# A change to a kernel

A Trainium2 kernel in raw Bass. Each change is traced through the code before it is run; then its result is given, and at the end why.

## The inputs

From the reference program:

~~~python
D_MODEL = 1024
BATCH = 1
SEQ = 512
DEPTH = 1
CHUNK = 64
ROPE_THETA = 10000.0
EPS = 1e-6
RET_HEADS = 4
RET_DK = 64
RET_DV = 128
SWA_Q_HEADS = 8
SWA_KV_HEADS = 2
SWA_HD = 64
SWA_WINDOW = 128
SWA_WINDOW_CHUNKS = SWA_WINDOW // CHUNK
HG_HEADS = 4
HG_DK = 128
HG_DV = 128
HG_BLOCK = 16
MEM_LEN = 256
MEM_HEADS = 4
MEM_HD = 128
D_FF = 2816
CONV_W = 3
N_BRANCH = 3
BRANCH_W = 512
IN_SIZES = (RET_HEADS * RET_DK, RET_HEADS * RET_DK, RET_HEADS * RET_DV, RET_HEADS * RET_DV,
            SWA_Q_HEADS * SWA_HD, SWA_KV_HEADS * SWA_HD, SWA_KV_HEADS * SWA_HD,
            HG_HEADS * HG_DK, HG_HEADS * HG_DK, HG_HEADS * HG_DV, HG_HEADS * HG_DV,
            N_BRANCH * D_MODEL)
IN_COLS = sum(IN_SIZES)
kernel_name = "hybrid_ret_swa_hgrn2_block"
_drawn_inputs = setup_inputs
def setup_inputs(seed: int = 0) -> dict:
    key = jax.random.key(seed)
    ks = jax.random.split(key, 24)
    f32 = jnp.float32
    def w(k, shape, fan_in):
        return jax.random.normal(k, shape, f32) * (fan_in ** -0.5)
    def gain(k, shape):
        return 1.0 + 0.02 * jax.random.normal(k, shape, f32)
    positions = (jnp.arange(SEQ, dtype=jnp.int32)[None, :]
                 + CHUNK * jax.random.randint(ks[2], (BATCH, 1), 0, 64, dtype=jnp.int32))
    return {
        "x": jax.random.normal(ks[0], (BATCH, SEQ, D_MODEL), f32),
        "mem": jax.random.normal(ks[1], (BATCH, MEM_LEN, D_MODEL), f32),
        "positions": positions,
        "norm_mix_g": gain(ks[3], (DEPTH, D_MODEL)),
        "w_in": w(ks[4], (DEPTH, D_MODEL, IN_COLS), D_MODEL),
        "swa_sinks": 0.5 * jax.random.normal(ks[5], (DEPTH, SWA_Q_HEADS), f32),
        "hg_lb_logits": jax.random.normal(ks[6], (DEPTH, HG_HEADS * HG_DK), f32),
        "hg_norm_g": gain(ks[7], (DEPTH, HG_HEADS * HG_DV)),
        "w_branch": w(ks[8], (DEPTH, N_BRANCH, BRANCH_W, D_MODEL), BRANCH_W),
        "w_out": w(ks[9], (DEPTH, D_MODEL, D_MODEL), D_MODEL),
        "norm_mem_g": gain(ks[10], (DEPTH, D_MODEL)),
        "mem_norm_g": gain(ks[11], (DEPTH, D_MODEL)),
        "w_mq": w(ks[12], (DEPTH, D_MODEL, MEM_HEADS * MEM_HD), D_MODEL),
        "w_mkv": w(ks[13], (DEPTH, D_MODEL, 2 * MEM_HEADS * MEM_HD), D_MODEL),
        "w_mo": w(ks[14], (DEPTH, MEM_HEADS * MEM_HD, D_MODEL), MEM_HEADS * MEM_HD),
        "norm_ffn_g": gain(ks[15], (DEPTH, D_MODEL)),
        "w_up": w(ks[16], (DEPTH, D_MODEL, 2 * D_FF), D_MODEL),
        "conv_w": w(ks[17], (DEPTH, CONV_W, 2 * D_FF), CONV_W),
        "conv_b": 0.01 * jax.random.normal(ks[18], (DEPTH, 2 * D_FF), f32),
        "w_down": w(ks[19], (DEPTH, D_FF, D_MODEL), D_FF),
        "final_norm_g": gain(ks[20], (D_MODEL,)),
    }
def setup_inputs(seed=0):
    import zlib
    import numpy as np
    out = dict(_drawn_inputs(seed))
    spreads = {}
    factors = {'norm_mix_g': 3.476,
     'swa_sinks': 64.0,
     'hg_norm_g': 8.0,
     'norm_mem_g': 8.0,
     'mem_norm_g': 8.0,
     'norm_ffn_g': 13.243,
     'conv_b': 26.127,
     'final_norm_g': 8.663}
    for name, (base, spread) in spreads.items():
        noise = np.random.default_rng([zlib.crc32(name.encode()), seed]).standard_normal(out[name].shape)
        drawn = base * np.exp(spread * noise) if base else spread * noise
        out[name] = __import__('jax').numpy.asarray(drawn.astype(out[name].dtype))
    for name, factor in factors.items():
        out[name] = (out[name] * factor).astype(out[name].dtype)
    return out
~~~

## The kernel

This version passes the check below. Parts that the changes do not touch are left out, as marked.

~~~python
from contextlib import ExitStack
import numpy as np
import concourse.bass as bass
from concourse import mybir
ALU = mybir.AluOpType
ACT = mybir.ActivationFunctionType
F32 = mybir.dt.float32
F32R = mybir.dt.float32r
I32 = mybir.dt.int32
U32 = mybir.dt.uint32
AX_X = mybir.AxisListType.X
P = 128
D = 1024
S = 512
KD = D // P
NT = S // P
EPS = 1e-6
L = 64
BR = 512
KB = BR // P
# ... lines 21 to 28 left out
C_HQ, C_HF, C_HI, C_HO = 2304, 2816, 3328, 3840
C_GATE = 4352
PAIRS = [C_HF, C_HF + 256, C_HQ, C_HQ + 256, C_HI, C_HI + 256, C_HO, C_HO + 256,
# ... lines 32 to 46 left out
K_ID = 0
K_MASK = K_ID + P
K_DECAY = K_MASK + 4 * P
K_INV = K_DECAY + H * S
# ... lines 51 to 64 left out
class Slot:
    def __init__(self, c, i=None, per=0):
        self.c, self.i, self.per = c, i, per
        self.s = c % 2
    def __add__(self, k):
        return Slot(self.c + k, self.i, self.per)
    def n(self, k=0):
        return self.c + k if self.i is None else self.i * self.per + (self.c + k)
    def loads(self):
        c = 32 * (self.c // 2 + self.s)
        return c if self.i is None else self.i * (16 * self.per) + c
class Order:
    def __init__(self, eng, own):
        self.eng, self.own, self.count, self.i, self.per = eng, own, {}, None, {}
    def sig(self, ins, sem=None):
        sem = self.own if sem is None else sem
# ... lines 81 to 83 left out
    def settle(self):
        n = self.count[self.last.name]
        per = self.per.get(self.last.name, 0)
        self.eng.wait_ge(self.last, n if self.i is None or not per else self.i * per + n)
# ... lines 88 to 95 left out
def hybrid_layer(nc, x, mem, positions, norm_mix_g, w_in, swa_sinks, hg_lb_logits, hg_norm_g, w_branch,
# ... lines 97 to 99 left out
    with ctx:
        KIB = 1024
# ... lines 102 to 108 left out
        H_AT = base[0]
        hH = fixed("hH", [P, KD, S], F32R)
        hL = fixed("hL", [P, KD, S], F32R)
        raw = [fixed(f"raw{s}", [P, 2048]) for s in range(2)]
        wH = [fixed(f"wH{s}", [P, 2048], F32R) for s in range(2)]
        wL = [fixed(f"wL{s}", [P, 2048], F32R) for s in range(2)]
        ident = fixed("ident", [P, P])
# ... lines 116 to 122 left out
        A = U0 + 16 * KIB
        U = [U0, U0 + 8 * KIB] + [A + 8 * KIB * i for i in range(6)]
        U_AT = A + 48 * KIB
        U_R = U_AT + 20 * KIB
# ... lines 127 to 136 left out
        T = U_C + 18 * KIB
# ... lines 138 to 150 left out
        invf = at("invf", T + 1632, [P, 32])
# ... lines 152 to 154 left out
        xtok = at("xtok", U_R, [P, NT, D])
        junk = at("junk", U[0], [P, D])
        rows_conv = at("rows_conv", U[2], [2 * KF, 4, P])
        rows_gain = at("rows_gain", U[2] + 2 * KIB, [KD, 5, P])
        rows_hg = at("rows_hg", U[2] + 5 * KIB, [H, 2, P])
        rows_pos = at("rows_pos", U[2] + 6 * KIB, [NT, P], I32)
        rows_posf = at("rows_posf", U[2] + 6 * KIB + 512, [NT, P])
        posf = at("posf", U[3] + 32, [P, NT])
        ang = at("ang", U[3] + 1024, [P, NT, 32])
# ... lines 164 to 234 left out
        B = A + 77 * KIB
# ... lines 236 to 245 left out
        junk2 = at("junk2", B + 16 * KIB, [P, S])
        ostat = at("ostat", B + 18 * KIB, [P, NT, 8])
# ... lines 248 to 259 left out
        def res_half(t, half):
            return res[:, :, t, 4 * half:4 * half + 4, :].rearrange("p c k j -> p k c j")
        def as_res(row):
            return row.rearrange("p (k c j) -> p k c j", c=4, j=32)
        otok = at("otok", H_AT, [P, NT, D])
        gainF = at("gainF", H_AT + 24 * KIB, [P, D])
        m1 = at("m1", A + 77 * KIB, [P, 2, S])
        uv = at("uv", A + 77 * KIB + 4160, [P, 2, S])
        uu = at("uu", H_AT + 28 * KIB, [P, 2, S])
        g11 = at("g11", H_AT + 16 * KIB, [P, S])
        ps = ctx.enter_context(nc.psum_tensor("ps", [P, 8, S], F32))
        def sems(names):
            return [ctx.enter_context(nc.semaphore(name)) for name in names.split()]
        raw_in = sems("raw_in0 raw_in1")
        x_in = sems("x_in0 x_in1 x_in2 x_in3 x_in4 x_in5 x_in6 x_in7")
        ident_in, const_in, par_in, mem_in, x2_in, out_done = sems(
            "ident_in const_in par_in mem_in x2_in out_done")
        mix_in, mix_T, mix_par, pos_in, inv_in, pos_f, pos_T = sems("mix_in mix_T mix_par pos_in inv_in pos_f pos_T")
        hi_ready, lo_ready, first_done, slot_done, taken = sems("hi_ready lo_ready first_done slot_done taken")
        first_in = sems("first_in0 first_in1 first_in2")
        first_half, half_ready = sems("first_half half_ready")
# ... lines 281 to 307 left out
        d_seed = sems("d_seed")[0]
        d_hi, d_lo, d_done = sems("d_hi d_lo d_done")
        d_sum, d_m1, d_out = sems("d_sum d_m1 d_out")
# ... lines 311 to 321 stand in the diff
            def load(n, *pieces):
                if n.c >= 2:
                    sp.wait_ge(lo_ready, n.n(-1))
                for dst, src in pieces:
                    sp.dma_start(dst, src).then_inc(raw_in[n.s], 16)
            def load_pair(n, w, c0):
                v = raw[n.s][:, :].rearrange("p (k c) -> p k c", k=KD)
                load(n, *((v[:, k:k + 4, :], w[:, k:k + 4, bass.ds(c0, 256)]) for k in (0, 4)))
# ... lines 330 to 342 left out
            def load_down(i):
                n = Slot(N_DN + i)
                if i < 2:
                    sp.wait_ge(lo_ready, n.n(-1))
# ... lines 347 to 351 left out
                sp.dma_start(raw[n.s][:, 0:S], w_down[0, rows, 0:S]).then_inc(raw_in[n.s], 16)
                sp.dma_start(raw[n.s][:, S:4 * S], t123[rows].rearrange("p q c -> p (q c)")).then_inc(raw_in[n.s], 16)
            def load_late(m):
                p, (i, k) = m // NG, GROUPS[m % NG]
                s, half = place(m)
                sp.wait_ge(d_lo, lows(m - 4) if m >= 4 else 3 * (NP - 2 + s) + 2 + half)
                rows = slice(P * i, P * (i + k))
                low = slice(FF // 2 + P * i, FF // 2 + P * (i + k))
                src = (t4[rows, :], w_down[0, low, 0:S], w_down[0, low, S:D])[p]
# ... lines 361 to 384 stand in the diff
            sp.dma_start(rows_gain[:, 4, :], final_norm_g.rearrange("(k p) -> k p", p=P)).then_inc(par_in, 16)
            sp.dma_start(rows_hg[:, 0, :], hg_norm_g[0].rearrange("(k p) -> k p", p=P)).then_inc(par_in, 16)
            sp.dma_start(rows_hg[:, 1, :], hg_lb_logits[0].rearrange("(k p) -> k p", p=P)).then_inc(par_in, 16)
# ... lines 388 to 394 stand in the diff
                         consts[:, K_DECAY:K_DECAY + H * S].rearrange("p (h t) -> p h t", h=H)[:, :, 0:P]
                         ).then_inc(const_in, 16)
            for r in range(2):
                for v in range(2):
                    c = K_DECAY + S * (2 * v + r) + 1
                    sp.dma_start(qdec[L * r:L * r + L, v, :],
                                 consts[0, c:c + P].partition_broadcast(L)).then_inc(const_in, 16)
# ... lines 402 to 406 left out
            def swaps(dst, src, sem):
                for b in range(4):
                    o = 32 * (b ^ 1)
                    sp.dma_start(dst[32 * b:32 * b + 32], src[o:o + 32]).then_inc(sem, 16)
# ... lines 411 to 418 left out
            for c in range(N_G0, N_LINE):
# ... lines 420 to 426 left out
                if c == N_G0 + 8:
                    sp.wait_ge(ya_ready, 1)
                    sp.dma_start(memtok[:, :, :], mem[0].rearrange("(t p) d -> p t d", p=P)).then_inc(mem_in, 16)
            sp.wait_ge(slot_done, N_G1)
            sp.dma_start(xtok2[:, :, :], xsrc).then_inc(x2_in, 16)
            def moves(dst, src, tiles, sem):
                for m in tiles:
                    a, c = m // 4, m % 4
                    sp.dma_start(dst[32 * c:32 * c + 32, a], src[32 * a:32 * a + 32, c]).then_inc(sem, 16)
# ... lines 436 to 462 left out
            for i in range(TURN + 1, TURN + 5):
                for k in range(2):
                    load_up(Slot(N_UP + 2 * i + k), i + NP * k)
                    sp.wait_ge(turned, 6 + KD)
                    for m in range(2 * (2 * (i - TURN - 1) + k), 2 * (2 * (i - TURN - 1) + k) + 2):
                        a, c = m // 4, m % 4
                        sp.dma_start(res[32 * a:32 * a + 32, c], tblk[32 * c:32 * c + 32, a]).then_inc(x2_in, 16)
# ... lines 470 to 474 left out
            sp.wait_ge(slot_done, N_DN)
            sp.dma_start(gainF[:, :], final_norm_g.partition_broadcast(P)).then_inc(g_row, 16)
# ... lines 477 to 481 left out
            for i, t in enumerate((2, 3, 0)):
                sp.wait_ge(o_fin, i + 1)
                sp.dma_start(osrc[:, t, :], otok[:, t, :]).then_inc(out_done, 16)
            sp.wait_ge(o_fin, 4)
            sp.dma_start(osrc[:, 1, S:D], otok[:, 1, S:D]).then_inc(out_done, 16)
            sp.wait_ge(out_done, 16 * 5)
        @block.gpsimd
        def _(pool):
            for i in range(NT):
                pool.memset(hatt[:, i], 0.0).then_inc(att_zero, 1)
            def weight_sums(r):
# ... lines 493 to 497 left out
                if r < NP:
                    a, b = rows(r)
                    pool.dma_start(t123[a, 1, :], w_down[0, a, 0:S]).then_inc(t_sum, 16)
                    pool.dma_start(t123[a, 2, :], w_down[0, a, S:D]).then_inc(t_sum, 16)
                    pool.dma_start(t123[a, 0, :], w_down[0, b, S:D]).then_inc(t_sum, 16)
                    pool.dma_start(t4[a, :], w_down[0, b, 0:S]).then_inc(t_sum, 16)
                if 0 <= r - 1 < NP:
                    a, b = rows(r - 1)
                    pool.dma_start(t123[a, 1, :], w_down[0, a, S:D], accum_op=ALU.add).then_inc(t_sum, 16)
                    pool.dma_start(t123[a, 2, :], w_down[0, b, S:D], accum_op=ALU.add).then_inc(t_sum, 16)
# ... lines 508 to 513 left out
            for r in range(8):
                pool.wait_ge(slot_done, 3 + r)
# ... lines 516 to 521 left out
            for r in range(8, NP + 3):
                pool.wait_ge(slot_done, N_G0 + r - 7)
                weight_sums(r)
            for k in range(2 * KD):
                pool.wait_ge(x_sq, k + 1)
                if k % KD == 0:
                    if k:
                        pool.wait_ge(n_ms, 1)
                    pool.tensor_copy(ssqT[:, :], sqr[:, :]).then_inc(x_acc, 1)
                else:
                    pool.wait_ge(x_acc, k)
                    pool.tensor_tensor(ssqT[:, :], ssqT[:, :], sqr[:, :], ALU.add).then_inc(x_acc, 1)
            pool.wait_ge(g_row, 16)
            pool.wait_ge(d_out, 9)
            pool.tensor_tensor(g11[:, :], otok[:, 1, 0:S], gainF[:, 0:S], ALU.mult).then_inc(d_gain, 1)
        @block.tensor
        def _(pe):
            def product(out_ap, terms, done=None, start=True, stop=True, ready=None, first=1):
                for k, (lh, ll, rh, rl) in enumerate(terms):
                    if ready is not None:
                        pe.wait_ge(ready, first + k)
                    for m, (a, b) in enumerate(((lh, rh), (lh, rl), (ll, rh))):
                        last = pe.matmul(out_ap, a, b, start=start and k + m == 0,
                                         stop=stop and m == 2 and k == len(terms) - 1)
                if done is not None:
                    last.then_inc(done, 1)
                return last
            def enter(n, banks=True):
                pe.wait_ge(lo_ready, n.n(1))
# ... lines 551 to 555 left out
            def tile_product(n, c, kt, cols, k0, k1, xh, xl, done, xk0=0, width=S, ready=None, first=1):
                vh, vl = weights(n, kt, cols)
                b = 2 * n.s + c
                cc = P * c if cols > P else 0
# ... lines 560 to 566 left out
            def half_V(n, k0):
                enter(n)
                vh, vl = weights(n, KD // 2, BR)
# ... lines 570 to 576 left out
            def mem_V(n, xh, xl):
                enter(n)
                vh, vl = weights(n, KD, 256)
# ... lines 580 to 584 left out
            def transposes(blocks, done):
                for out_ap, in_ap in blocks:
                    k = in_ap.shape[0]
                    last = pe.transpose(out_ap, in_ap, ident[0:k, 0:k])
                last.then_inc(done, 1)
            def rows_of(cols, bank, done):
# ... lines 591 to 593 left out
                last.then_inc(done, 1)
            def column_sums(groups, bank, done):
# ... lines 596 to 599 left out
                last.then_inc(done, 1)
            def row_sums(a, bank, done):
                pe.matmul(ps[:, bank, :], ones[:, 0:1].to_broadcast([P, P]), a, start=True, stop=True).then_inc(done, 1)
            def x_tile(t, k):
                return pe.transpose(ps[:, 4 + k % 4, P * t:P * t + P], xtok[:, t, P * k:P * k + P], ident[:, :])
# ... lines 605 to 631 stand in the diff
                          for i in range(4)]
                blocks += [(ps[:, 7, R_GAIN + KD * i:R_GAIN + KD * (i + 1)], rows_gain[:, i, :])
                           for i in range(1, 5)]
                blocks += [(ps[:, 7, R_HG + H * i:R_HG + H * (i + 1)], rows_hg[:, i, :]) for i in range(2)]
                transposes(blocks, par_T)
            def levels(li, ks, banks_free):
# ... lines 638 to 731 left out
                                     sPT[0:k, w, :].rearrange("p (a t) -> p a t", a=2), start=True, stop=True)
                last.then_inc(s_o, 1)
            def job(n):
# ... lines 735 to 741 stand in the diff
                                            wide[:, i, t].rearrange("p q f -> p (q f)")) for t in range(NT)], tab_out)
                elif n == 5:
                    pe.wait_ge(par_ready, 1)
# ... lines 745 to 820 left out
                    s_values(hf)
            for c in range(N_G0):
                n = Slot(c)
# ... lines 824 to 850 stand in the diff
                if between is not None:
                    between()
                tile_product(n, 1, 12, P, KD, 12, yh, yl, slot_done, KD)
# ... lines 854 to 869 left out
            for c in range(4):
                n = Slot(N_OUT + c)
                enter(n)
                vh, vl = weights(n, KD, 256)
                def projected(e):
# ... lines 875 to 881 left out
                    last.then_inc((first_done, slot_done)[e], 1)
# ... lines 883 to 921 left out
            def mem_values(n, t):
                vh, vl = weights(n, KD, 256)
# ... lines 924 to 942 left out
            for c in range(4):
                n = Slot(N_MO + c)
                if c == 0:
                    enter(n)
                    vh, vl = weights(n, KB, 256)
# ... lines 948 to 963 left out
            def first_up(n):
                enter(n)
                vh, vl = weights(n, KD, 256)
                for ks in (range(KD - 2), range(KD - 2, KD)):
                    for e in range(2):
                        f = slice(P * e, P * e + P)
                        last = KD - 1 in ks
                        product(ps[:, 2 * n.s + e, :],
                                [(vh[:, k, f], vl[:, k, f], hH[:, k, :], hL[:, k, :]) for k in ks],
                                (first_done, slot_done)[e] if last else None, start=not last, stop=last,
                                ready=None if e else x_lo, first=KD + ks[0] + 1)
# ... lines 975 to 990 left out
            def late_product(m, t):
                p, (i, k) = m // NG, GROUPS[m % NG]
                s, half = place(m)
# ... lines 994 to 1002 left out
            for i in range(NP):
                for q, b in enumerate((4, 6, 2, 0)):
# ... lines 1005 to 1009 left out
                    if i == NP - 1:
                        last.then_inc(d_sum, 1)
                if i < NP - 1:
                    last.then_inc(d_done, 1)
            for m in range(STEPS - 3):
                if m % NG == 0:
                    pe.wait_ge(d_seed, 2 * (m // NG) + 2)
                pe.wait_ge(d_lo, lows(m))
                for t in range(2):
                    last = late_product(m, t)
                    if m % NG == NG - 1:
                        last.then_inc(d_sum, 1)
                if m % NG < NG - 1:
                    last.then_inc(d_done, 1)
            for t in range(2):
# ... lines 1025 to 1027 left out
                last.then_inc(d_sum, 1)
        @block.scalar
        def _(act):
            q = Order(act, act_step)
            def do(out_ap, in_ap, fn, sem=None, **kw):
                q.sig(act.activation(out_ap, in_ap, fn, **kw), sem)
            def hi(n, width=2048):
                act.wait_ge(raw_in[n.s], n.loads())
                if n.c >= 2:
# ... lines 1037 to 1072 stand in the diff
            do(trig[:, 0], ang[:, :, :], ACT.Sin, fn_out, scale=0.5)
            do(trig[:, 1], ang[:, :, :], ACT.Sin, fn_out)
            def job(n):
                if n == 2:
# ... lines 1077 to 1140 left out
                if n in (23, 25):
                    hf = (n - 23) // 2
                    for b in range(4):
                        act.wait_ge(s_T, 4 * hf + b + 1)
                        do(sPT[:, 4 * b:4 * b + 4, :], ps[:, 4 + b, :].rearrange("p (u t) -> p u t", u=4), ACT.Copy,
                           s_PT)
                if n in (24, 26):
                    hf = (n - 24) // 2
                    act.wait_ge(s_o, hf + 1)
                    do(ybH[:, :, 256 * hf:256 * hf + 256], ps[:, 4:6, :].rearrange("p v (a t) -> p (v a) t", a=2),
                       ACT.Copy, s_hi)
                if n == 25:
                    act.wait_ge(mem_in, 16)
                    for t in range(MT):
                        if t:
                            q.settle()
                        do(mjunk[:, :], memtok[:, t, :], ACT.Square, accum_out=memst[:, t:t + 1])
                    q.settle()
                    do(memst[:, 2:4], memst[:, 0:2], ACT.Sqrt, m_std, scale=1.0 / D, bias=eps[:, 0:1])
                    act.wait_ge(m_rs, 1)
                    for t in range(MT):
                        do(memtok[:, t, :], memtok[:, t, :], ACT.Copy, m_norm if t else None,
                           scale=memst[:, 4 + t:5 + t])
            def gate_sigmoid(n):
# ... lines 1165 to 1171 stand in the diff
                    hi(Slot(c + 2), 12 * P)
                job(c)
                if c >= N_G0 and c != 22:
                    gate_sigmoid(Slot(c))
            for c in range(N_LINE, N_G2):
                n = Slot(c)
                hi(n + 1, 12 * P)
                gate_sigmoid(n)
                if c >= N_G2 - 2:
                    act.wait_ge(mem_in, 16 + 16 * 16)
                    for k in range(4 * (c - N_G2 + 2), 4 * (c - N_G2 + 3)):
                        do(mem_row(memH, k), mT[:, :, k], ACT.Copy, m_hi, scale=par[:, G_MEMN + k:G_MEMN + k + 1])
            def mix_upper(n):
                j = n.n(-N_G2)
                act.wait_ge(mix_sum, n.n(1 - N_G2))
                do(mixH[:, bass.ds(j, 1), :], mix[:, bass.ds(j, 1), :], ACT.Copy, mix_hi)
            turns = KD // 2
            with act.Fori(0, turns) as i:
                q.enter(i, [(hi_ready, 2), (g_sig, 2), (mix_hi, 2)])
# ... lines 1191 to 1214 left out
            def keys_upper(n, h):
                for e in range(2):
                    act.wait_ge((first_done, slot_done)[e], n.n(1))
# ... lines 1218 to 1232 left out
            def a_exps(h):
# ... lines 1234 to 1236 left out
                for t in range(NT):
                    do(mP[h % 2][:, t, :], ps[:, 4 + t // 2, 256 * (t % 2):256 * (t % 2) + 256], ACT.Exp,
                       a_exp if t == NT - 1 else None, scale=scale, bias=mstat[:, 1, h, t:t + 1],
                       accum_out=mstat[:, 2, h, t:t + 1])
# ... lines 1241 to 1286 left out
            def down_upper(i):
                n = Slot(N_DN + i)
                act.wait_ge(f_sum, 4 * i + 4)
                if i == 0:
                    act.wait_ge(x2_in, 528)
# ... lines 1292 to 1294 left out
            def down_weights(i):
                n = Slot(N_DN + i)
                act.wait_ge(raw_in[n.s], n.loads())
                if i < 2:
                    act.wait_ge(slot_done, n.n(-1))
                for c in (0, D):
                    upper(i, wH[n.s][:, c:c + D], raw[n.s][:, c:c + D])
            def late_upper(m):
                p, (i, k) = m // NG, GROUPS[m % NG]
                s, half = place(m)
                if m in (2, 3):
                    act.wait_ge(d_sum, 4)
                elif m < 2:
                    act.wait_ge(d_done, NP - 1)
                elif (m - 4) % NG == NG - 1:
                    act.wait_ge(d_sum, 6 + 2 * ((m - 4) // NG))
# ... lines 1311 to 1323 left out
            with act.Fori(0, turns) as i:
                q.enter(i, [(hi_ready, 2), (f_tap[0], 2), (f_tap[1], 2), (f_silu, 2)])
                for k in range(2):
                    n = Slot(N_UP + 2 + k, i, 2)
                    ffn(n, i + (1 + NP * k), lambda: hi(n + 2))
                q.leave(turns)
            ffn(Slot(N_DN - 2), NP - 1, lambda: down_upper(0))
            down_weights(0)
            down_upper(1)
            ffn(Slot(N_DN - 1), 2 * NP - 1, lambda: down_weights(1))
# ... lines 1334 to 1342 stand in the diff
                for t in tiles:
                    do(as_res(ps[:, b + t % 2, :]), res_half(t, half), ACT.Copy, d_seed)
            for m in range(STEPS):
                late_upper(m)
                if m == 0:
                    act.wait_ge(d_sum, 1)
                    do(m1[:, :, :], ps[:, 4:6, :], ACT.Copy, d_m1)
                    act.wait_ge(d_m1, 1)
                    seeds((2, 3), 0, 4)
# ... lines 1352 to 1360 stand in the diff
                        square_of(t, 1, o_sum)
                    do(ostat[:, 0, 5:6], eps[:, 0:1], ACT.Sqrt)
                elif m == 10:
                    for t in (2, 3):
                        act.wait_ge(d_out, 4 + t)
                        square_of(t, 0, None)
                        q.settle()
                        act.wait_ge(o_inv, 2)
                        std(t, 0)
                elif m == 16:
                    for t in range(2):
# ... lines 1372 to 1379 stand in the diff
            act.wait_ge(o_inv, 8)
            act.wait_ge(d_gain, 1)
            do(otok[:, 1, 0:S], g11[:, :], ACT.Copy, o_act, scale=ostat[:, 1, 3:4])
            act.wait_ge(o_act, 1)
            act.dma_start(out[0, P:2 * P, 0:S], otok[:, 1, 0:S]).then_inc(out_done, 16)
        @block.vector
        def _(dve):
            q = Order(dve, dve_step)
            def tt(out_ap, a, b, op, sem=None):
                q.sig(dve.tensor_tensor(out_ap, a, b, op), sem)
            def ts(out_ap, a, s1, s2, op0, op1=None, sem=None):
                q.sig(dve.tensor_scalar(out_ap, a, s1, s2, op0, op1) if op1 is not None
                      else dve.tensor_scalar(out_ap, a, s1, None, op0), sem)
            def stt(out_ap, a, s, b, op0, op1, sem=None):
                q.sig(dve.scalar_tensor_tensor(out_ap, a, s, b, op0, op1), sem)
            def copy(out_ap, a, sem=None):
                q.sig(dve.tensor_copy(out_ap, a), sem)
            def lo(n, width=2048):
                dve.wait_ge(hi_ready, n.n(1))
                tt(wL[n.s][:, 0:width], raw[n.s][:, 0:width], wH[n.s][:, 0:width].bitcast(F32), ALU.subtract, lo_ready)
# ... lines 1400 to 1407 left out
            dve.wait_ge(pos_in, 16)
# ... lines 1409 to 1412 left out
            def whole_turns(dst, f):
# ... lines 1414 to 1416 left out
                ts(dst[:, :, :], dst[:, :, :], MAGIC, None, ALU.subtract)
            def take_off(dst, f, some):
                for part in some:
                    q.settle()
                    stt(ang[:, :, :], dst[:, :, :], -part * f, ang[:, :, :], ALU.mult, ALU.add)
            def turns_off(i):
# ... lines 1423 to 1459 stand in the diff
            copy(par[:, 0:G_MIX], ps[:, 7, 0:G_MIX])
            copy(par[:, G_MIX + KD:R_ALL], ps[:, 7, G_MIX + KD:R_ALL], par_ready)
            q.settle()
            logits = par[:, R_HG + H:R_HG + 2 * H]
            tt(lbt[:, 0, :], logits, logits, ALU.subtract, fn_arg)
# ... lines 1465 to 1484 left out
            def read_T(n, dst0, dst1):
                for e, (dst, ready, sem) in enumerate(((dst0, first_done, None), (dst1, slot_done, taken))):
                    dve.wait_ge(ready, n.n(1))
                    tt(dst, ps[:, 2 * n.s + e, :], rstd_row[:, :], ALU.mult, sem)
            def read_V(n, dst):
                for t in range(NT):
                    if t % 2 == 0:
                        dve.wait_ge((first_done, slot_done)[t // 2], n.n(1))
                    ts(dst[:, t, :], ps[:, t, :], rstd[:, t:t + 1], None, ALU.mult, sem=taken if t % 2 else None)
            def halves(t, size):
                return t[:, :, :].rearrange("p h (n two t) -> p (h n) two t", two=2, t=size)
            def wider(e, size, sem):
# ... lines 1497 to 1500 left out
                tt(g, g, pairs[:, :, 0:1].to_broadcast([P, n, size]), ALU.mult, sem)
# ... lines 1502 to 1521 left out
            def job(n):
# ... lines 1523 to 1526 left out
                elif n == 1:
# ... lines 1528 to 1530 left out
                    for b in range(4):
                        ts(wide[:, 0, :, b, :], whole[0][:, :, :], -2.0, 1.0, ALU.mult, ALU.add)
                        ts(wide[:, 1, :, b, :], trig[:, 1], 1.0 if b % 2 else -1.0, None, ALU.mult,
                           sem=wide_ready if b == 3 else None)
# ... lines 1535 to 1938 left out
            def late_lower(m):
                p, (i, k) = m // NG, GROUPS[m % NG]
                s, half = place(m)
# ... lines 1942 to 1983 left out
            def part(tiles, c):
                for t in tiles:
                    ts(ostat[:, t, 4:5], ostat[:, t, c:c + 1], 1.0 / D, EPS, ALU.mult, ALU.add, sem=o_inv)
            def inverse(t):
                q.sig(dve.reciprocal(ostat[:, t, 3:4], ostat[:, t, 2:3]), o_inv)
            def scaled(t, a, b, sem):
                stt(otok[:, t, a:b], otok[:, t, a:b], ostat[:, t, 3:4], gainF[:, a:b], ALU.mult, ALU.mult, sem)
            def added(t, b, src, c, op, sem):
                tt(otok[:, t, S * c:S * c + S], ps[:, b + t % 2, :], src[:, t % 2, :], op, sem)
            for m in range(STEPS):
                if m == 1:
                    dve.wait_ge(d_m1, 1)
                    dve.wait_ge(d_sum, 2)
                    tt(uu[:, :, :], m1[:, :, :], ps[:, 6:8, :], ALU.subtract, d_out)
                elif m == 2:
                    dve.wait_ge(d_sum, 3)
                    q.settle()
                    dve.wait_ge(d_out, 1)
                    tt(uv[:, :, :], uu[:, :, :], ps[:, 2:4, :], ALU.add, d_out)
                    dve.wait_ge(d_sum, 4)
                    tt(uu[:, :, :], uu[:, :, :], ps[:, 0:2, :], ALU.add, d_out)
                elif m == 3:
                    dve.wait_ge(d_out, 3)
                    tt(over(2, 1), uu[:, :, :], ps[:, 2:4, :], ALU.add, d_out)
                elif m == 7:
                    dve.wait_ge(d_out, 4)
                    dve.wait_ge(x2_in, 528)
# ... lines 2011 to 2016 stand in the diff
                        added(t, 4, uu, 0, ALU.add, d_out)
                elif m == 10:
                    dve.wait_ge(o_sum, 2)
                    part((2, 3), 1)
                elif m in (12, 13):
                    t = m - 10
                    dve.wait_ge(g_row, 16)
                    dve.wait_ge(o_sum, t + 1)
                    inverse(t)
                    q.settle()
                    scaled(t, 0, D, o_fin)
                elif m == 15:
                    for t in range(2):
                        dve.wait_ge(d_sum, 7 + t)
                        added(t, 6, m1, 0, ALU.add, d_out)
# ... lines 2032 to 2044 stand in the diff
def shape_constants():
    c = np.zeros((P, K_ALL), np.float32)
    c[:, K_ID:K_ID + P] = np.eye(P)
# ... lines 2048 to 2071 left out
~~~

## The check

Each version is built for the chip and then run in the instruction-level simulator with its race detector on. The run must end, and the outputs must be finite and agree with the reference within bounds. A version can fail by a data race, a semaphore race, a deadlock, NaN or inf, wrong values, a read of memory that it has not written, or a refusal by the build. The simulator fills memory that was never written with NaN and refuses most reads of bytes that still belong to an earlier tile.

## Change 1, to the kernel above

~~~diff
--- before.py
+++ after.py
@@ -311,11 +311,14 @@
         g_row, d_gain, o_sum, o_inv, o_fin, o_act = sems("g_row d_gain o_sum o_inv o_fin o_act")
         t123 = nc.dram_tensor("t123", (NP * P, 3, S), F32, kind="Internal").ap()
         t4 = nc.dram_tensor("t4", (NP * P, S), F32, kind="Internal").ap()
+        def kp(w):
+            return w.rearrange("(k p) c -> p k c", p=P)
+        def first_slot(j):
+            v = raw[0][:, :].rearrange("p (k c) -> p k c", k=KD)
+            return v[:, 2 * j:2 * j + 2, :], kp(w_in[0])[:, 2 * j:2 * j + 2, PAIRS[0]:PAIRS[0] + 256]
         block = ctx.enter_context(nc.Block())
         @block.sync
         def _(sp):
-            def kp(w):
-                return w.rearrange("(k p) c -> p k c", p=P)
             win, wout, wmq, wmkv = kp(w_in[0]), kp(w_out[0]), kp(w_mq[0]), kp(w_mkv[0])
             wmo, wup = kp(w_mo[0]), kp(w_up[0])
             wbr = [kp(w_branch[0, b]) for b in range(3)]
@@ -361,24 +364,19 @@
                 dst = raw[s][:, D * half:D * half + S * k].rearrange("p (k c) -> p k c", k=k)
                 sp.dma_start(dst, src.rearrange("(k p) c -> p k c", p=P)).then_inc(d_in[m % 4], 16)
             xsrc = x[0].rearrange("(t p) d -> p t d", p=P)
-            def x_half(t, half):
-                c = slice(D // 2 * half, D // 2 * half + D // 2)
-                sp.dma_start(xtok[:, t, c], xsrc[:, t, c]).then_inc(x_in[NT * half + t], 16)
-            def first_slot(part, k0, k1):
-                v = raw[0][:, :].rearrange("p (k c) -> p k c", k=KD)
-                sp.dma_start(v[:, k0:k1, :], win[:, k0:k1, PAIRS[0]:PAIRS[0] + 256]).then_inc(first_in[part], 16)
-            x_half(0, 0)
-            sp.dma_start(ident[:, :], consts[:, K_ID:K_ID + P]).then_inc(ident_in, 16)
-            sp.dma_start(rows_gain[:, 0, :], norm_mix_g[0].rearrange("(k p) -> k p", p=P)).then_inc(mix_in, 16)
-            sp.dma_start(rows_pos[:, :], positions[0].rearrange("(t p) -> t p", p=P)).then_inc(pos_in, 16)
-            for t in range(1, NT):
-                x_half(t, 0)
-            sp.dma_start(invf[:, :], consts[:, K_INV:K_INV + 32]).then_inc(inv_in, 16)
-            first_slot(0, 0, 2)
-            first_slot(1, 2, 4)
-            for t in range(NT):
-                x_half(t, 1)
-            first_slot(2, 4, KD)
+            def x_quarter(j):
+                c = slice(2 * P * j, 2 * P * j + 2 * P)
+                for t in range(NT):
+                    sp.dma_start(xtok[:, t, c], xsrc[:, t, c]).then_inc(x_in[NT * (j // 2) + t], 16)
+            x_quarter(0)
+            x_quarter(1)
+            sp.dma_start(*first_slot(2)).then_inc(first_in[2], 16)
+            x_quarter(2)
+            sp.dma_start(*first_slot(3)).then_inc(first_in[2], 16)
+            x_quarter(3)
+            v = raw[1][:, :].rearrange("p (k c) -> p k c", k=KD)
+            for k in (0, 4):
+                sp.dma_start(v[:, k:k + 4, :], win[:, k:k + 4, PAIRS[1]:PAIRS[1] + 256]).then_inc(raw_in[1], 16)
             sp.dma_start(rows_gain[:, 1, :], norm_mem_g[0].rearrange("(k p) -> k p", p=P)).then_inc(par_in, 16)
             sp.dma_start(rows_gain[:, 2, :], mem_norm_g[0].rearrange("(k p) -> k p", p=P)).then_inc(par_in, 16)
             sp.dma_start(rows_gain[:, 3, :], norm_ffn_g[0].rearrange("(k p) -> k p", p=P)).then_inc(par_in, 16)
@@ -388,7 +386,6 @@
             sp.dma_start(rows_conv[:, 0:3, :],
                          conv_w[0].rearrange("j (k p) -> k j p", p=P)).then_inc(par_in, 16)
             sp.dma_start(rows_conv[:, 3, :], conv_b[0].rearrange("(k p) -> k p", p=P)).then_inc(par_in, 16)
-            load_pair(Slot(1), win, PAIRS[1])
             sp.dma_start(masks[:, :, :],
                          consts[:, K_MASK:K_MASK + 4 * P].rearrange("p (i t) -> p i t", i=4)).then_inc(const_in, 16)
             sp.dma_start(decay[:, :, :],
@@ -605,27 +602,25 @@
             def busy(turns):
                 for _ in range(turns):
                     pe.matmul(ps[:, 3, 0:P], restart[:, 0:P], restart[:, P:2 * P], start=True, stop=True)
-            def x_half(half):
+            def x_quarter(j):
+                if j >= 2:
+                    pe.wait_ge(h_ready, 2 * j - 2)
                 for t in range(NT):
-                    pe.wait_ge(x_in[NT * half + t], 16)
-                    for k in range(4 * half, 4 * half + 4):
+                    pe.wait_ge(x_in[NT * (j // 2) + t], 16 * (j % 2 + 1))
+                    for k in range(2 * j, 2 * j + 2):
                         last = x_tile(t, k)
                         if t == NT - 1:
                             last.then_inc(xT_out, 1)
-                    if half == 0 and t == 0:
+                    if j == 0 and t == 0:
                         pe.wait_ge(mix_in, 16)
                         transposes([(ps[:, 2, R_GAIN:R_GAIN + KD], rows_gain[:, 0, :])], mix_T)
-                    if half == 0 and t == 1:
-                        pe.wait_ge(pos_f, 1)
-                        transposes([(ps[:, 2, 256:256 + NT], rows_posf[:, :])], pos_T)
             pe.wait_ge(set_up, 1)
             busy(6)
             pe.wait_ge(ident_in, 16)
-            x_half(0)
+            x_quarter(0)
+            pe.wait_ge(pos_f, 1)
+            transposes([(ps[:, 2, 256:256 + NT], rows_posf[:, :])], pos_T)
             busy(3)
-            def second_half():
-                pe.wait_ge(h_ready, 4)
-                x_half(1)
             def parameters():
                 pe.wait_ge(par_in, 8 * 16)
                 blocks = [(ps[:, 7, R_CONV + 2 * KF * i:R_CONV + 2 * KF * (i + 1)], rows_conv[:, i, :])
@@ -735,7 +730,7 @@
                 if n == 0:
                     pe.wait_ge(rstd_ready, 1)
                     rows_of(rstd, 4, row_out)
-                elif n == 1:
+                elif n == 2:
                     pe.wait_ge(wide_ready, 1)
                     for i in range(2):
                         transposes([(ps[:, 5 + i, P * t:P * t + P],
@@ -824,27 +819,39 @@
                 if c in WIDE:
                     half_V(n, WIDE[c][1])
                 elif c < N_G0 - 1:
-                    if c:
+                    if c > 1:
                         pair_T(n, hH, hL)
                     else:
                         vh, vl = weights(n, KD, 256)
-                        def piece(e, ks, done=None, ready=None):
+                        def piece(e, ks, ready=None):
                             cc = slice(P * e, P * e + P)
-                            product(ps[:, e, :], [(vh[:, k, cc], vl[:, k, cc], hH[:, k, :], hL[:, k, :]) for k in ks],
-                                    done, ks[0] == 0, ks[-1] == KD - 1, ready, ks[0] + 1)
-                        for part in range(2):
-                            pe.wait_ge(half_ready, part + 1)
-                            piece(0, range(2 * part, 2 * part + 2), None, h_ready)
-                        piece(1, range(0, 2))
-                        second_half()
-                        piece(1, range(2, 4))
-                        pe.wait_ge(lo_ready, 1)
-                        piece(0, range(4, KD), first_done, h_ready)
-                        piece(1, range(4, KD), slot_done)
-                        parameters()
+                            product(ps[:, 2 * n.s + e, :],
+                                    [(vh[:, k, cc], vl[:, k, cc], hH[:, k, :], hL[:, k, :]) for k in ks],
+                                    (first_done, slot_done)[e] if ks[-1] == KD - 1 else None,
+                                    ks[0] == 0, ks[-1] == KD - 1, ready, ks[0] + 1)
+                        if c == 0:
+                            for j in range(4):
+                                if j == 3:
+                                    pe.wait_ge(lo_ready, 1)
+                                else:
+                                    pe.wait_ge(half_ready, j + 1)
+                                piece(0, range(2 * j, 2 * j + 2), h_ready)
+                                if j < 3:
+                                    x_quarter(j + 1)
+                                piece(1, range(2 * j, 2 * j + 2))
+                        else:
+                            pe.wait_ge(half_ready, 4)
+                            piece(0, range(4))
+                            piece(1, range(4))
+                            parameters()
+                            pe.wait_ge(lo_ready, 2)
+                            piece(0, range(4, KD))
+                            job(0)
+                            piece(1, range(4, KD))
                 else:
                     pair_T(n, hH, hL)
-                job(c)
+                if c >= 2:
+                    job(c)
             def gate_and_branch(n, yh, yl, between=None):
                 enter(n)
                 tile_product(n, 0, 12, P, 0, KD, hH, hL, first_done)
@@ -1037,36 +1044,40 @@
                     act.wait_ge(slot_done, n.n(-1))
                 do(wH[n.s][:, 0:width], raw[n.s][:, 0:width], ACT.Copy, hi_ready)
             def square_sum(t):
-                act.wait_ge(x_in[t], 16)
-                act.wait_ge(x_in[NT + t], 16)
+                act.wait_ge(x_in[t], 32)
+                act.wait_ge(x_in[NT + t], 32)
                 if t:
                     q.settle()
                 do(junk[:, :], xtok[:, t, :], ACT.Square, accum_out=ssq[:, t:t + 1])
-            def first_hi(part):
-                act.wait_ge(first_in[part], 16)
-                f = (slice(0, 512), slice(512, 1024), slice(1024, 2048))[part]
-                do(wH[0][:, f], raw[0][:, f], ACT.Copy, hi_ready if part == 2 else first_half)
+            def first_hi(j):
+                act.wait_ge(first_in[min(j, 2)], 32 if j == 3 else 16)
+                f = slice(512 * j, 512 * j + 512)
+                do(wH[0][:, f], raw[0][:, f], ACT.Copy, hi_ready if j == 3 else first_half)
             def h_upper(k):
                 act.wait_ge(xT_out, k + 1)
                 do(hH[:, k, :], ps[:, 4 + k % 4, :], ACT.Copy, h_hi, scale=par[:, G_MIX + k:G_MIX + k + 1])
+            act.dma_start(ident[:, :], consts[:, K_ID:K_ID + P]).then_inc(ident_in, 16)
+            act.dma_start(rows_gain[:, 0, :], norm_mix_g[0].rearrange("(k p) -> k p", p=P)).then_inc(mix_in, 16)
+            act.dma_start(*first_slot(0)).then_inc(first_in[0], 16)
+            act.dma_start(rows_pos[:, :], positions[0].rearrange("(t p) -> t p", p=P)).then_inc(pos_in, 16)
+            act.dma_start(*first_slot(1)).then_inc(first_in[1], 16)
+            act.dma_start(invf[:, :], consts[:, K_INV:K_INV + 32]).then_inc(inv_in, 16)
             act.wait_ge(set_up, 1)
             do(eps[:, 1:2], eps[:, 0:1], ACT.Copy)
             act.wait_ge(mix_par, 1)
-            h_upper(0)
-            first_hi(0)
-            h_upper(1)
-            first_hi(1)
-            h_upper(2)
-            h_upper(3)
-            for t in range(NT - 1):
+            for j in range(4):
+                h_upper(2 * j)
+                first_hi(j)
+                h_upper(2 * j + 1)
+            for k in range(2):
+                act.wait_ge(raw_in[1], 16 * (k + 1))
+                f = slice(1024 * k, 1024 * k + 1024)
+                do(wH[1][:, f], raw[1][:, f], ACT.Copy, hi_ready if k else first_half)
+            for t in range(NT):
                 square_sum(t)
-            first_hi(2)
-            for k in range(4, KD):
-                h_upper(k)
-            square_sum(NT - 1)
-            hi(Slot(1))
             q.settle()
             do(rstd[:, NT:2 * NT], ssq[:, 0:NT], ACT.Sqrt, std_ready, scale=1.0 / D, bias=eps[:, 0:1])
+            hi(Slot(2))
             act.wait_ge(fn_arg, 1)
             do(lbt[:, 1, :], lbt[:, 0, :], ACT.Exp, fn_out)
             act.wait_ge(fn_arg, 2)
@@ -1165,7 +1176,7 @@
                 act.wait_ge(g_in, n.n(1 - N_G0))
                 do(gate[n.s][:, :], gate[n.s][:, :], ACT.Sigmoid, g_sig)
             for c in range(N_LINE):
-                if c and c not in (4, 23):
+                if c > 1 and c not in (4, 23):
                     hi(Slot(c + 1), 2048 if c + 1 < N_G0 else 12 * P)
                 if c == 22:
                     gate_sigmoid(Slot(c))
@@ -1334,9 +1345,10 @@
             for i in range(2, NP):
                 down_upper(i)
                 down_weights(i)
-            def square_of(t, c, sem):
+            def square_of(t, c, sem, src=None):
                 q.settle()
-                do(junk2[:, :], otok[:, t, S * c:S * c + S], ACT.Square, sem, accum_out=ostat[:, t, c:c + 1])
+                do(junk2[:, :], otok[:, t, S * c:S * c + S] if src is None else src, ACT.Square, sem,
+                   accum_out=ostat[:, t, c:c + 1])
             def std(t, c):
                 do(ostat[:, t, 2:3], ostat[:, t, c:c + 1], ACT.Sqrt, o_sum, scale=1.0 / D, bias=ostat[:, t, 4:5])
             def seeds(tiles, half, b):
@@ -1352,9 +1364,6 @@
                 elif m == 3:
                     act.wait_ge(d_out, 1)
                     seeds((0, 1), 0, 6)
-                elif m == 5:
-                    act.wait_ge(d_out, 3)
-                    seeds((0, 1), 1, 0)
                 elif m == 8:
                     act.wait_ge(d_out, 5)
                     for t in (2, 3):
@@ -1372,8 +1381,8 @@
                         act.wait_ge(d_out, 8 + t)
                         square_of(t, 0, o_sum)
             for t in range(2):
-                act.wait_ge(d_out, 10 + t)
-                square_of(t, 1, None)
+                act.wait_ge(d_sum, 9 + t)
+                square_of(t, 1, None, ps[:, t, :])
                 q.settle()
                 act.wait_ge(o_inv, 6)
                 std(t, 1)
@@ -1423,37 +1432,43 @@
                 dst, f = steps[i]
                 whole_turns(dst, f)
                 take_off(dst, f, parts[:2])
-            dve.wait_ge(pos_T, 1)
-            copy(posf[:, :], ps[:, 2, 256:256 + NT])
-            q.settle()
-            dve.wait_ge(inv_in, 16)
-            for t in range(NT):
-                ts(ang[:, t, :], invf[:, :], posf[:, t:t + 1], None, ALU.mult)
-            turns_off(0)
-            def first_lo(part):
-                if part == 2:
+            def first_lo(j):
+                if j == 3:
                     dve.wait_ge(hi_ready, 1)
                 else:
-                    dve.wait_ge(first_half, part + 1)
-                f = (slice(0, 512), slice(512, 1024), slice(1024, 2048))[part]
+                    dve.wait_ge(first_half, j + 1)
+                f = slice(512 * j, 512 * j + 512)
                 tt(wL[0][:, f], raw[0][:, f], wH[0][:, f].bitcast(F32), ALU.subtract,
-                   lo_ready if part == 2 else half_ready)
+                   lo_ready if j == 3 else half_ready)
+            def second_lo(k):
+                if k:
+                    dve.wait_ge(hi_ready, 2)
+                else:
+                    dve.wait_ge(first_half, 4)
+                f = slice(1024 * k, 1024 * k + 1024)
+                tt(wL[1][:, f], raw[1][:, f], wH[1][:, f].bitcast(F32), ALU.subtract, lo_ready if k else half_ready)
+            def angles():
+                dve.wait_ge(pos_T, 1)
+                copy(posf[:, :], ps[:, 2, 256:256 + NT])
+                q.settle()
+                dve.wait_ge(inv_in, 16)
+                for t in range(NT):
+                    ts(ang[:, t, :], invf[:, :], posf[:, t:t + 1], None, ALU.mult)
             def h_lower(k):
                 dve.wait_ge(h_hi, k + 1)
                 stt(hL[:, k, :], ps[:, 4 + k % 4, :], par[:, G_MIX + k:G_MIX + k + 1], hH[:, k, :].bitcast(F32),
                     ALU.mult, ALU.subtract, h_ready)
-            h_lower(0)
-            first_lo(0)
-            h_lower(1)
-            first_lo(1)
-            h_lower(2)
-            h_lower(3)
-            turns_off(1)
+            for j in range(4):
+                h_lower(2 * j)
+                first_lo(j)
+                h_lower(2 * j + 1)
+                if j == 0:
+                    angles()
+                elif j < 3:
+                    turns_off(j - 1)
+            second_lo(0)
+            second_lo(1)
             turns_off(2)
-            first_lo(2)
-            for k in range(4, KD):
-                h_lower(k)
-            lo(Slot(1))
             dve.wait_ge(std_ready, 1)
             q.sig(dve.reciprocal(rstd[:, 0:NT], rstd[:, NT:2 * NT]), rstd_ready)
             dve.wait_ge(par_T, 1)
@@ -2011,6 +2026,11 @@
                     for t in (2, 3):
                         y = as_res(otok[:, t, S:D])
                         tt(y, res_half(t, 1), y, ALU.subtract, d_out if t == 3 else None)
+                elif m == 5:
+                    dve.wait_ge(x2_in, 528)
+                    dve.wait_ge(d_out, 3)
+                    for t in range(2):
+                        tt(as_res(ps[:, t, :]), res_half(t, 1), as_res(uv[:, t, :]), ALU.subtract, d_seed)
                 elif m == 9:
                     for t in (2, 3):
                         dve.wait_ge(d_sum, 3 + t)
@@ -2032,13 +2052,15 @@
                 late_lower(m)
             dve.wait_ge(o_sum, 6)
             part((0, 1), 0)
+            def last_half(t, sem):
+                stt(otok[:, t, S:D], ps[:, t, :], ostat[:, t, 3:4], gainF[:, S:D], ALU.mult, ALU.mult, sem)
             for t in range(2):
-                dve.wait_ge(d_sum, 9 + t)
-                added(t, 0, uv, 1, ALU.subtract, d_out)
                 dve.wait_ge(o_sum, 7 + t)
                 inverse(t)
                 q.settle()
-                scaled(t, S * t, D, o_fin)
+                last_half(t, o_fin if t else None)
+                if t == 0:
+                    scaled(t, 0, S, o_fin)
 _INS = ["x", "mem", "positions", "norm_mix_g", "w_in", "swa_sinks", "hg_lb_logits", "hg_norm_g", "w_branch", "w_out",
         "norm_mem_g", "mem_norm_g", "w_mq", "w_mkv", "w_mo", "norm_ffn_g", "w_up", "conv_w", "conv_b", "w_down",
         "final_norm_g"]
~~~

### Trace

1. Diff by hunk.
   - `kp` and `first_slot` move above the block.
   - SP: x now comes in quarters, so each `x_in` semaphore takes two DMAs. Slot-0 weights arrive as four pieces, and pieces 2 and 3 share `first_in[2]`. The slot-1 load is written out on `raw_in[1]`.
   - PE: `x_quarter` replaces `x_half`; the `pos_T` transposes move; products for c = 0 and c = 1 are cut into pieces; `job(0)` moves inside c = 1, and the n == 1 job becomes n == 2.
   - ACT: issues six DMAs; `first_hi` has four parts; slot-1 upper halves take two steps; `hi(Slot(2))` comes earlier.
   - Tail: DVE seeds banks 0 and 1, ACT squares PSUM directly, and `last_half` replaces `added`/`scaled`.
   - DVE start: `first_lo`, `second_lo` and `angles` are reordered.

2. PE banks at the start. Quarter j writes banks 4 + k%4. j = 0 uses banks 4, 5 and j = 1 uses 6, 7. j = 2 waits `h_ready` 2, so `h_lower` 0 and 1 have read banks 4 and 5. j = 3 waits `h_ready` 4, covering banks 6 and 7. ACT read each bank before DVE did, by `h_hi`. These bank reuses are ordered.

3. Counts of the split halves. `first_half` reaches 3 from `first_hi` 0..2, then 4 from the first slot-1 step; `hi_ready` goes 1, then 2. DVE waits 1, 2, 3, then `hi_ready` 1, then `first_half` 4, then `hi_ready` 2. `half_ready` reaches 4, and `lo_ready` 1 then 2. PE waits `half_ready` 1, 2, 3, `lo_ready` 1, `half_ready` 4, `lo_ready` 2. Each of these semaphores has a single incrementing engine, and the counts agree.

4. Does c = 1 overwrite bank 2 or 7 too soon? Banks 2 and 3 are opened after `half_ready` 4, which `second_lo(0)` posts. `angles()` read bank 2 earlier on DVE and settled. Bank 7 takes the parameters after c = 0's last piece waited `h_ready` 8. Bank 4 takes the rstd rows later still. No conflict appears.

5. Could the new order lock? ACT runs `h_upper`, `first_hi`, the slot-1 steps, squares, the sqrt, then `hi(Slot(2))`. The last needs `slot_done` 1, from PE c = 0. Besides the x loads, that needs only `h_ready` and lower halves, both issued earlier on ACT and DVE. `job(0)` needs `rstd_ready`, which DVE reaches after `std_ready`, before its `par_T` wait. PE issued `parameters()` before `job(0)` and waits there only on DMAs. No cycle shows; the unseen body of DVE job 1 could add a wait on `tab_out`, and nothing is claimed about it.

6. Loads of slot 0 and slot 1. `Slot(1).loads()` is 32, `Slot(2).loads()` is 32 on `raw_in[0]`, and `Slot(3).loads()` is 64. The two explicit slot-1 DMAs post 32 on `raw_in[1]`. The totals fit.

7. Do the partial waits on DMA semaphores hold? SP issues `x_quarter(0)` then `x_quarter(1)`, both doing `.then_inc(x_in[NT * (j // 2) + t], 16)`. For j = 0 and 1 with t = 0, both are `x_in[0]`. SP makes no wait between the two DMAs. PE in quarter 0 does `pe.wait_ge(x_in[0], 16)` and transposes `xtok[:, 0, 0:256]`.

   The Trainium skill's DMA page says that a DMA's 16 comes as up to sixteen independent engine completions, and that issue order on a queue is not completion order. It names this very pattern: two in-flight DMAs on one semaphore let the earlier DMA's wait pass on the later one's increments. For example, 15 from quarter 0 and 1 from quarter 1 make 16 while one engine's partitions are still unwritten. Nothing else holds PE there: `set_up` and `ident_in` concern other things. The old code used one semaphore per (half, t), with one DMA each.

8. Is the pattern repeated? `first_in[2]`: pieces 2 and 3 are both issued without a wait, and ACT waits 16 for j = 2 and 32 for j = 3; the 16 is ambiguous. `raw_in[1]`: two DMAs for k = 0 and 4, with ACT waiting 16 then 32; again the 16 is ambiguous. `x_in[4 + t]` repeats it for quarters 2 and 3; PE's `h_ready` 2 does not order those DMAs, since SP runs free. Waits for 32 in `square_sum` are whole totals and are sound.

9. Tail seeds. ACT posts `d_seed` at m = 0 and m = 3; DVE posts the last two at its m = 5, with `d_out` 3 closing `uv` and its own earlier reads of banks 0 and 1. Can DVE's increments meet PE's wait for 4? DVE reaches m = 5 after `late_lower(4)`, whose wait is left out; ACT's m = 3 seeds precede `late_upper(4)`. If that wait is on `late_upper(4)`, the order holds; the line is unseen. The value res − uv plus products equals the old products plus res minus uv.

10. Tail reads. ACT squares `ps[:, t, :]` after `d_sum` 9 + t. DVE's `last_half` reads the same bank after `o_sum` 7 + t, posted by `std` after a settle, so reads do not overlap. `last_half` takes one PSUM tensor, one SBUF tensor and a pointer scalar, which VectorE allows. `o_fin` gives 3 from `scaled(0, 0, S)` and 4 from `last_half(1)`, matching SP. `d_out` 10 and 11 are no longer posted, and their printed waits are gone.

11. Weighing. Engine counts, banks and the tail appear sound. The first fault is at `pe.wait_ge(x_in[0], 16)`, where increments of two unordered DMAs can meet one wait; `first_in[2]` and `raw_in[1]` follow. Stale `xtok` would be the consequence, but the wait itself is what a race detector would meet first. The forecast is a semaphore race; the remaining doubt is whether the check credits same-queue DMAs with order.

Verdict before the run: it fails with a semaphore race (chance of passing: 24 in 100).

### Result

The version failed with a semaphore race.

~~~text
SemaphoreRace: PE (I-890) waits for semaphore $102 x_in0 >= 16, which can be met by SP (I-194) (incremented it to 16) and also by SP (I-198) (incremented it to 32): on hardware the wait may pass after either.
~~~

## Trying a fix

Step 7 found this: PE's wait for 16 on x_in0 ($102) is the message's I-890, and SP's I-194 and I-198 are the quarter 0 and 1 loads. Each wait needs a single DMA or the full total; step 8's first_in[2] and raw_in[1] are mended too.

~~~diff
--- before.py
+++ after.py
@@ -367,6 +367,7 @@
             def x_quarter(j):
                 c = slice(2 * P * j, 2 * P * j + 2 * P)
-                for t in range(NT):
-                    sp.dma_start(xtok[:, t, c], xsrc[:, t, c]).then_inc(x_in[NT * (j // 2) + t], 16)
+                for h in range(2):
+                    t = slice(2 * h, 2 * h + 2)
+                    sp.dma_start(xtok[:, t, c], xsrc[:, t, c]).then_inc(x_in[2 * j + h], 16)
             x_quarter(0)
             x_quarter(1)
@@ -607,5 +608,5 @@
                     pe.wait_ge(h_ready, 2 * j - 2)
                 for t in range(NT):
-                    pe.wait_ge(x_in[NT * (j // 2) + t], 16 * (j % 2 + 1))
+                    pe.wait_ge(x_in[2 * j + t // 2], 16)
                     for k in range(2 * j, 2 * j + 2):
                         last = x_tile(t, k)
@@ -1045,11 +1046,11 @@
                 do(wH[n.s][:, 0:width], raw[n.s][:, 0:width], ACT.Copy, hi_ready)
             def square_sum(t):
-                act.wait_ge(x_in[t], 32)
-                act.wait_ge(x_in[NT + t], 32)
+                for j in range(4):
+                    act.wait_ge(x_in[2 * j + t // 2], 16)
                 if t:
                     q.settle()
                 do(junk[:, :], xtok[:, t, :], ACT.Square, accum_out=ssq[:, t:t + 1])
             def first_hi(j):
-                act.wait_ge(first_in[min(j, 2)], 32 if j == 3 else 16)
+                act.wait_ge(first_in[min(j, 2)], 32 if j >= 2 else 16)
                 f = slice(512 * j, 512 * j + 512)
                 do(wH[0][:, f], raw[0][:, f], ACT.Copy, hi_ready if j == 3 else first_half)
@@ -1071,5 +1072,5 @@
                 h_upper(2 * j + 1)
             for k in range(2):
-                act.wait_ge(raw_in[1], 16 * (k + 1))
+                act.wait_ge(raw_in[1], 32)
                 f = slice(1024 * k, 1024 * k + 1024)
                 do(wH[1][:, f], raw[1][:, f], ACT.Copy, hi_ready if k else first_half)
~~~

Each quarter now comes as two DMAs of two token tiles, so the eight x_in semaphores carry one DMA each and no semaphore is added. The waits on first_in[2] and raw_in[1] ask for the full 32, which SP posts without waiting on ACT, so no lock arises. The remaining risk is a fault hidden behind this one: d_seed, now posted by ACT and DVE, or a left-out wait on tab_out. Chance of passing: 77 in 100.

The patched version passed the check.

The race is gone and no second fault shows. The patch cures the fault at the wait: each `x_in` semaphore now takes one DMA. Some waits now cover more than in change 1: PE and ACT wait for pairs of token tiles, `first_hi(2)` also waits for piece 3, and the first slot-1 step for both halves. The hunks for `first_in[2]` and `raw_in[1]` were not tested alone, and the patched version was not run on a chip.

## Why change 1 failed

The rule behind the message is that an increment which a wait does not count must be ordered after that wait, or after the increments that it counts. Quarter 1's increments of `x_in[0]` were ordered after neither, and by the Trainium skill's DMA page they can then fill the count of 16 before quarter 0 has landed. The try's words "a single DMA or the full total" are stricter than this rule: `raw_in[1]` later takes the loads of slot 3 as well, and the waits for 32 are safe because SP issues those only after `lo_ready` 2, which follows the waits. Before the change each half and tile had its own `x_in` semaphore with a single DMA, so a wait for 16 was a wait for the whole of it.

A run on a chip could read stale data: the DMA page reports stale partitions seen on trn2 when two in-flight DMAs share a semaphore. This kernel was not run on one.

The trace in hindsight. The forecast was right, and step 7 decided it.

Of step 8's further cases, `x_in[4 + t]` now takes one DMA each, while `first_in[2]` and `raw_in[1]` are still shared by two DMAs but no longer waited on at 16; no run reported them by themselves. Step 11's doubt, whether same-queue DMAs count as ordered, is settled for the increments here: the check does not order those of the two loads, although SP issues both. Step 9's seeding by DVE and step 5's job order leaned on left-out lines; both stand unchanged in the patched version, so the check accepts them there.

To carry over. When a load is cut into more DMAs on an existing semaphore, check every wait below the new total: with both DMAs in flight, an intermediate multiple of 16 does not show that either has landed in full.
